# A change to a kernel

A Trainium2 kernel in Tile. Each change is traced through the code before it is run; then its result is given, and at the end why.

## The inputs

From the reference program:

~~~python
D_MODEL = 1024
BATCH = 1
SEQ = 128
DEPTH = 2
DEC_BATCH = 1
DEC_SEQ = 1024
PAST_LEN = 128
GRID_W = 64
MLA_HEADS = 8
Q_LORA = 256
KV_LORA = 128
QK_NOPE = 64
QK_ROPE = 32
V_HEAD = 64
QK_HEAD = QK_NOPE + QK_ROPE
MLA_W = MLA_HEADS * V_HEAD
CONV_W = 256
CONV_GROUPS = 4
RET_HEADS = 4
RET_DK = 64
RET_DV = 64
RET_W = RET_HEADS * RET_DV
RET_CHUNK = 128
MIX_W = MLA_W + CONV_W + RET_W
IN_COLS = Q_LORA + KV_LORA + QK_ROPE + 3 * CONV_W + 2 * RET_HEADS * RET_DK + 2 * RET_W
FFN_HIDDEN = ((8 * D_MODEL // 3 + 255) // 256) * 256
Q_BLOCK = 128
ROPE_THETA = 10000.0
EPS = 1e-6
kernel_name = "hybrid_mla_conv_retention_dit_step"
_drawn_inputs = setup_inputs
def setup_inputs(seed: int = 0) -> dict:
    key = jax.random.key(seed)
    ks = jax.random.split(key, 25)
    f32 = jnp.float32
    def nrm(k, shape, scale=1.0):
        return jax.random.normal(k, shape, f32) * scale
    def gain(k, shape):
        return 1.0 + 0.05 * jax.random.normal(k, shape, f32)
    p = 1.0 - jnp.power(2.0, -5.0 - jnp.arange(RET_HEADS, dtype=f32))
    decay_logit = jnp.log(p) - jnp.log1p(-p)
    return {
        "x_prompt": nrm(ks[0], (BATCH, SEQ, D_MODEL)),
        "x_sample": nrm(ks[1], (DEC_BATCH, DEC_SEQ, D_MODEL)),
        "cache_ckv": nrm(ks[2], (DEC_BATCH, DEPTH, PAST_LEN, KV_LORA)),
        "cache_kpe": nrm(ks[3], (DEC_BATCH, DEPTH, PAST_LEN, QK_ROPE)),
        "state_ret": nrm(ks[4], (DEC_BATCH, DEPTH, 2, RET_HEADS, RET_DK, RET_DV), 0.1),
        "c": nrm(ks[5], (DEC_BATCH, D_MODEL)),
        "c_ctx": nrm(ks[6], (D_MODEL,)),
        "ada_w": nrm(ks[7], (DEPTH, D_MODEL, 6 * D_MODEL), 0.3 * D_MODEL ** -0.5),
        "ada_b": nrm(ks[8], (DEPTH, 6 * D_MODEL), 0.01),
        "norm1_g": gain(ks[9], (DEPTH, D_MODEL)),
        "norm2_g": gain(ks[10], (DEPTH, D_MODEL)),
        "w_in": nrm(ks[11], (DEPTH, D_MODEL, IN_COLS), D_MODEL ** -0.5),
        "q_norm_g": gain(ks[12], (DEPTH, Q_LORA)),
        "kv_norm_g": gain(ks[13], (DEPTH, KV_LORA)),
        "w_q_up": nrm(ks[14], (DEPTH, Q_LORA, MLA_HEADS * QK_HEAD), Q_LORA ** -0.5),
        "w_kv_up": nrm(ks[15], (DEPTH, KV_LORA, MLA_HEADS * (QK_NOPE + V_HEAD)), KV_LORA ** -0.5),
        "q_head_norm_g": gain(ks[16], (DEPTH, QK_HEAD)),
        "k_head_norm_g": gain(ks[17], (DEPTH, QK_HEAD)),
        "conv_w": nrm(ks[18], (DEPTH, 3, CONV_W), 3 ** -0.5),
        "ret_decay_fwd": decay_logit[None, :] + nrm(ks[19], (DEPTH, RET_HEADS), 0.1),
        "ret_decay_bwd": decay_logit[None, :] + nrm(ks[20], (DEPTH, RET_HEADS), 0.1),
        "w_o": nrm(ks[21], (DEPTH, MIX_W, D_MODEL), MIX_W ** -0.5),
        "w_ffn_gate": nrm(ks[22], (DEPTH, D_MODEL, FFN_HIDDEN), D_MODEL ** -0.5),
        "w_ffn_up": nrm(ks[23], (DEPTH, D_MODEL, FFN_HIDDEN), D_MODEL ** -0.5),
        "w_ffn_down": nrm(ks[24], (DEPTH, FFN_HIDDEN, D_MODEL), FFN_HIDDEN ** -0.5),
    }
def setup_inputs(seed=0):
    import zlib
    import numpy as np
    out = dict(_drawn_inputs(seed))
    spreads = {}
    factors = {'cache_ckv': 8.0,
     'cache_kpe': 8.0,
     'state_ret': 8.0,
     'norm2_g': 4.689,
     'q_norm_g': 8.0,
     'q_head_norm_g': 8.0,
     'k_head_norm_g': 8.0}
    for name, (base, spread) in spreads.items():
        noise = np.random.default_rng([zlib.crc32(name.encode()), seed]).standard_normal(out[name].shape)
        drawn = base * np.exp(spread * noise) if base else spread * noise
        out[name] = __import__('jax').numpy.asarray(drawn.astype(out[name].dtype))
    for name, factor in factors.items():
        out[name] = (out[name] * factor).astype(out[name].dtype)
    return out
~~~

## The kernel

This version passes the check below. Parts that the changes do not touch are left out, as marked.

~~~python
from contextlib import ExitStack
import concourse.bass as bass
import concourse.tile as tile
from concourse import mybir
from concourse._compat import with_exitstack
F32 = mybir.dt.float32
F32R = mybir.dt.float32r
AF = mybir.ActivationFunctionType
ALU = mybir.AluOpType
AX = mybir.AxisListType
P = 128
L = 2
KD = 8
T = 1152
CH = 384
ORDER = (1, 2, 0)
HW = 288
HORDER = (1, 0)
NTT = 9
# ... lines 20 to 25 stand in the diff
IN_FM = ["rk0", "rk1", "rq0", "rq1", "rg0", "rg1", "q0", "q1", "kv",
         "gc0", "xi0", "gb0", "gc1", "xi1", "gb1"]
MAGIC = 0x5F3759DF
CT, CM, CB, RX = 0.7, 1.4, 0.7, 0.5
RA, RB, LEAD, GAP = 1.3, 0.7, 14, 5
def segs(c):
    if c == 0:
        return [(0, 128, 0), (128, 384, 1)]
    return [(c * CH, (c + 1) * CH, 1)]
def span(c):
    return (c * CH, CH) if isinstance(c, int) else c
def subs(w):
    return [min(o, w - P) for o in range(0, w, P)]
COLS = [[[(0, 64, 0, 0), (128, 352, 64, 1)], [(64, 128, 0, 0), (352, 576, 64, 1)]],
        [[(576, 864, 0, 1)], [(864, 1152, 0, 1)]]]
NSP = [[(0, 352), (352, 224)], [(576, 288), (864, 288)]]
class Net:
    def __init__(self, ctx, tc, a, o):
        self.tc, self.nc, self.a, self.o = tc, tc.nc, a, o
        pool = lambda n, **k: ctx.enter_context(tc.tile_pool(name=n, **k))
# ... lines 46 to 52 stand in the diff
        self.n = 0
        self.after = None
        self.fin = None
        self.ready = []
    def _nm(self, s):
        self.n += 1
        return f"{s}_{self.n}"
    def S(self, name, shape=(P, T), dt=F32):
        return self.sp.tile(list(shape), dt, tag="S", name=self._nm(name))
    def Tt(self, name, shape=(P, CH), dt=F32):
        return self.tp.tile(list(shape), dt, tag="T", name=self._nm(name))
    def sm(self, name, shape, dt=F32, bufs=2):
        return self.mp.tile(list(shape), dt, tag=name, name=self._nm(name), bufs=bufs)
    def C(self, name, shape, dt=F32):
        return self.cp.tile(list(shape), dt, tag=name, name=self._nm(name))
    def mm(self, shape=(P, CH)):
        return self.pm.tile(list(shape), F32, tag="mm", name=self._nm("mm"))
    def ax(self, shape=(P, 512)):
        return self.px.tile(list(shape), F32, tag="ax", name=self._nm("ax"))
    def order(self):
        q = []
# ... lines 74 to 86 stand in the diff
        a = self.a
        k, l = key[0], key[1]
        if k == "in":
            return a["w_in_fm"][l, key[2]], 1024
        if k == "woa":
# ... lines 92 to 109 stand in the diff
        for i in shape[1:]:
            n *= i
        names = "abc"[:len(shape) - 1]
        t = self.W()[:, :n]
        return t.rearrange(f"p ({' '.join(names)}) -> p {' '.join(names)}", **dict(zip(names[1:], shape[2:])))
# ... lines 115 to 142 stand in the diff
        with self.tc.issue_after(self.after):
            return self.nc.sync.dma_start(out=dst, in_=src)
    def W(self, dt=F32):
        return self.wp.tile([P, 1024], dt, tag="W", name=self._nm("W"), bufs=NW)
    def hilo(self, raw, hi, lo):
        self.nc.scalar.copy(hi, raw)
        self.nc.gpsimd.tensor_tensor(lo, raw, hi.bitcast(F32), op=ALU.subtract)
        return hi, lo
    def get(self, key, ahead=1):
        while not self.ready or (len(self.ready) <= ahead and self.qpos < len(self.queue)):
            self.prep_next()
        k, got = self.ready.pop(0)
        assert k == key, (k, key)
        return got
    def mm3(self, ps, terms, first=True, last=True):
        n = len(terms)
        for i, (wh, wl, xh, xl) in enumerate(terms):
            self.nc.tensor.matmul(ps, wh, xh, start=first and i == 0, stop=False)
            self.nc.tensor.matmul(ps, wh, xl, start=False, stop=False)
            self.nc.tensor.matmul(ps, wl, xh, start=False, stop=last and i == n - 1)
    def rsq(self, ms, shape):
        V = self.nc.vector
        y, t = self.sm("rsy", shape), self.sm("rst", shape)
        yi = y.bitcast(mybir.dt.int32)
        V.tensor_scalar(yi, ms.bitcast(mybir.dt.int32), 1, None, ALU.logical_shift_right)
        V.tensor_scalar(yi, yi, -1, MAGIC, ALU.mult, ALU.add)
        for _ in range(3):
            V.tensor_tensor(t, y, y, op=ALU.mult)
            V.scalar_tensor_tensor(t, t, -0.5, ms, ALU.mult, ALU.mult)
            V.scalar_tensor_tensor(y, t, 1.5, y, ALU.add, ALU.mult)
        return y
    def rms_cols(self, sqs, inv, heads=1):
        pc = self.ax((P, 3, heads))
        if heads == 1:
            for i, sq in enumerate(sqs):
                self.rms_sum(pc, sq, i == 0, i == len(sqs) - 1)
        else:
            for j in range(3):
                for i, sq in enumerate(sqs):
                    self.nc.tensor.matmul(pc[:, j, :], sq[:, j * P:(j + 1) * P], self.bsel,
                                          start=(i == 0), stop=(i == len(sqs) - 1))
        return self.rms_bcast(pc, inv)
    def rms_sum(self, pc, sq, first, last, t0=0):
        pc = pc.rearrange("p a b -> p (a b)")
        ss = subs(sq.shape[1])
        for j, o in enumerate(ss):
            self.nc.tensor.matmul(pc, sq[:, o:o + P], self.unit[:, t0 + j, :pc.shape[1]],
                                  start=first and j == 0, stop=last and j == len(ss) - 1)
    def rms_bcast(self, pc, inv):
        return self.rms_rows(self.rms_rsq(pc, inv), pc.shape[2])
    def rms_rsq(self, pc, inv):
        n = pc.shape[1] * pc.shape[2]
        ms = self.sm("rsm", (P, n))
        self.nc.vector.tensor_scalar(ms, pc.rearrange("p a b -> p (a b)"), inv, EPS, ALU.mult, ALU.add)
        return self.rsq(ms, (P, n))
    def rms_rows(self, y, heads=1, width=CH):
        nc = self.nc
        R = self.ax()[:, :width]
        if heads == 1:
            for j, o in enumerate(subs(width)):
                nc.tensor.matmul(R[:, o:o + P], y[:, j:j + 1].to_broadcast([P, P]), self.ident,
                                 start=True, stop=True)
            return R
        w = P // heads
        for j in range(3):
            for e in range(heads):
                i = j * heads + e
                nc.tensor.matmul(R[e * w:(e + 1) * w, j * P:(j + 1) * P], y[:, i:i + 1].to_broadcast([P, w]),
                                 self.ident, start=True, stop=True)
        return R
# ... lines 213 to 218 left out
        self.unit = self.C("unit", (P, 9, 9))
# ... lines 220 to 240 left out
    def ada_work(self, l, gs, slots=False):
        nc = self.nc
        for g in gs:
            ps = self.ax()
            for k in range(KD):
                ws = []
# ... lines 247 to 268 left out
        o, _ = VEC["sel"]
# ... lines 270 to 282 left out
    def ada_half(self, e, ks):
        nc = self.nc
        ws = []
# ... lines 286 to 289 left out
        self.after = i.ins
        return ws
    def ada_half_mm(self, ps, ws, ks=range(KD)):
# ... lines 293 to 297 left out
    def ada_half_cols(self, e, ps):
# ... lines 299 to 301 left out
        o, _ = VEC["sel2"]
# ... lines 303 to 307 left out
        hs = slice(4 * e, 4 * e + 4)
# ... lines 309 to 313 left out
    def tick(self, n=1):
        for _ in range(n):
            next(self.side, None)
    def norm_alloc(self, n=KD):
        hi = [self.S("hh", dt=F32R) for _ in range(n)]
        lo = [self.S("hl", dt=F32R) for _ in range(n)]
# ... lines 320 to 322 left out
        for _ in self.norm_sq_steps(x, c, out, engs):
            pass
        return out[0]
    def norm_sq_steps(self, x, c, out, engs=None):
        nc = self.nc
        t0, w = span(c)
        s = slice(t0, t0 + w)
        sqs = []
        for k in range(KD):
            t = self.Tt("sq", (P, w))
            nc.scalar.activation(t, x[k][:, s], AF.Square)
            if k < 2:
                sqs.append(t)
            else:
                (engs or (nc.vector, nc.gpsimd))[k % 2].tensor_tensor(sqs[k % 2], sqs[k % 2], t, op=ALU.add)
            if k == KD - 1:
                nc.vector.tensor_tensor(sqs[0], sqs[0], sqs[1], op=ALU.add)
                out.append(sqs[0])
            yield
    def norm_sum(self, sq):
        pc = self.ax((P, len(subs(sq.shape[1])), 1))
        self.rms_sum(pc, sq, True, True)
        return pc
# ... lines 346 to 349 left out
    def norm_apply(self, *args):
        for _ in self.norm_apply_steps(*args):
            pass
    def norm_apply_steps(self, l, w, x, h, c, y, ks=range(KD)):
        nc = self.nc
        s = slice(c * CH, (c + 1) * CH)
        for k in ks:
            t = self.Tt("xn")
            lo = h[1][k]
            for t0, t1, i in segs(c):
                A, B = self.ab[l][:, w, k, i:i + 1], self.mod[l][:, 3 * w, k, i:i + 1]
                r = slice(t0 - c * CH, t1 - c * CH)
                d = slice(t0, t1)
                nc.vector.scalar_tensor_tensor(t[:, r], x[k][:, d], A, y[:, r], ALU.mult, ALU.mult)
                nc.scalar.activation(h[0][k][:, d], t[:, r], AF.Identity, bias=B)
                if k % 2:
                    nc.scalar.activation(t[:, r], t[:, r], AF.Identity, bias=B)
                else:
                    nc.vector.scalar_tensor_tensor(lo[:, d], t[:, r], B, h[0][k][:, d].bitcast(F32), ALU.add, ALU.subtract)
            if k % 2:
                nc.gpsimd.tensor_tensor(lo[:, s], t, h[0][k][:, s].bitcast(F32), op=ALU.subtract)
            yield
    def fm(self, w, x, nk, c, ps, k0=0, k1=None):
# ... lines 373 to 382 left out
        V = nc.vector
        V.tensor_scalar(A, x, -1.0, None, ALU.mult)
        V.tensor_tensor(A, A, x, op=ALU.max)
# ... lines 386 to 389 left out
        V.tensor_tensor(Cc, Cc, Dd, op=ALU.mult)
        for _ in range(3):
# ... lines 392 to 394 left out
        V.tensor_tensor(Cc, Cc, Dd, op=ALU.mult)
        V.tensor_tensor(Dd, Cc, Cc, op=ALU.mult)
# ... lines 397 to 400 left out
        V.tensor_tensor(E, E, Cc, op=ALU.mult)
# ... lines 402 to 423 left out
        o, _ = VEC["kidx"]
# ... lines 425 to 431 left out
    def retention(self, l, rq, rk, rv, rg, mix):
# ... lines 433 to 475 left out
        for c in range(3):
            n0 = max(3 * c, 1)
# ... lines 478 to 508 left out
            cs = slice(c * CH, (c + 1) * CH)
            for p in range(2):
                sq = self.Tt("rsq")
# ... lines 512 to 518 left out
    def in_start(self, l):
        nc, a = self.nc, self.a
        R = {}
        tw = R["tw"] = []
        for k0 in range(0, KD, 3):
            n = min(3, KD - k0)
            view = lambda t: t[:, :n * 288].rearrange("p (a b) -> p a b", a=n)
            raw, hi, lo = view(self.W()), view(self.W(F32R)), view(self.W(F32R))
            nc.sync.dma_start(out=raw, in_=a["w_in_tm"][l, :, k0:k0 + n, :])
            tw.append(self.hilo(raw, hi, lo))
        kpe = R["kpe"] = self.sm("kpe", (P, 10, 32), bufs=1)
        nc.sync.dma_start(out=kpe[:, 9, :], in_=a["kpe_ctx"][l])
        rvt = [self.S("rv", (P, 9, P)) for _ in range(2)]
        R["rvt"] = rvt
        R["rv"] = lambda n, h: rvt[h // 2][:, n, h % 2 * 64:h % 2 * 64 + 64]
        return R
# ... lines 535 to 561 left out
    def in_first(self, x, ya, R, load_x):
# ... lines 563 to 575 left out
        for n, ps in zip(tms, pt):
            self._tm(ps, h, sl(n), R["tw"], half[0])
        for _ in range(2):
            self.rk_tiles(0, R)
        pr = [self.ax()[:, :CH] for _ in range(2)]
        sb = self.norm_sq(x, b, [nc.vector] * 2)
        self.fm(R["wrk"][0], h, KD, a, pr[0], 0, 4)
        yb = self.rms_rsq(self.norm_sum(sb), 1.0 / 1024)
        self.fm(R["wrk"][1], h, KD, a, pr[1], 0, 4)
        yb = self.rms_rows(yb)
# ... lines 586 to 598 left out
        for n, ps in zip(tms, pt):
            self._tm(ps, h, sl(n), R["tw"], half[1])
            self.tm_out(R, n, ps)
        sc = self.norm_sq(x, c)
        head = lambda c, i: self.in_chunk(0, h, R, c, i)
# ... lines 604 to 612 left out
    def in_proj(self, l, h, R, ticks):
# ... lines 614 to 622 left out
        yc = {}
        for i in range(2, len(IN_FM)):
# ... lines 625 to 639 left out
            for c in range(3):
                cs = slice(c * CH, (c + 1) * CH)
# ... lines 642 to 696 left out
    def _tm(self, ps, h, s, tw, ks=range(KD)):
# ... lines 698 to 703 left out
    def conv_u(self, gc, u, ps, c):
        cs = slice(c * CH, (c + 1) * CH)
# ... lines 706 to 708 left out
        o, _ = VEC["conv"]
# ... lines 710 to 715 left out
        self.nc.scalar.activation(hi, ps, AF.Copy, scale=g)
        self.nc.vector.scalar_tensor_tensor(lo, ps, g, hi.bitcast(F32), ALU.mult, ALU.subtract)
    def lat_sum(self, ps, pc, first, last, t0, more=None):
        sq = self.Tt("lsq")
# ... lines 720 to 723 left out
    def kv_scale(self, l, R, pc):
# ... lines 725 to 731 left out
        y2 = R["kvs2"] = self.sm("kvs2", (P, 10), bufs=1)
        nc.vector.tensor_tensor(y2, ys, ys, op=ALU.mult)
# ... lines 734 to 738 left out
    def mla_tables(self, l, R):
        nc, a = self.nc, self.a
        raw = self.Tt("cctx", (P, P))
# ... lines 742 to 744 left out
        nc.vector.tensor_tensor(cl, raw, ch.bitcast(F32), op=ALU.subtract)
        R["cctx"] = (ch, cl)
        cs = self.Tt("cossin", (P, 2, 8, 16))
        nc.sync.dma_start(out=cs, in_=a["rope"])
        o, _ = VEC["grope"]
# ... lines 750 to 762 left out
        nc.vector.reduce_sum(sk, t, axis=AX.X)
# ... lines 764 to 784 left out
    def pair_weights(self, l, p, R):
        if ("w", p) not in R:
            raw = self.W()[:, :640]
# ... lines 788 to 791 left out
    def pair_prep(self, l, p, R):
# ... lines 793 to 803 left out
        ssq = self.sm("ssq", (P, 4, 10))
# ... lines 805 to 810 left out
        for t in range(10):
# ... lines 812 to 831 left out
            sq = self.Tt("sqj", (P, 2, 96))
# ... lines 833 to 838 left out
        V = nc.vector
# ... lines 840 to 846 left out
        for b in range(2):
            self.rope(q[b][:, :, :, 64:96], R["rtab"][:, :, 4 * b:4 * b + 4])
            t0, n = 1 + 4 * b, 4 + b
# ... lines 850 to 863 left out
        nc, V = self.nc, self.nc.vector
        pr, prv, r = R["pr", p]
        at = self.attn_tile(p, R)
# ... lines 867 to 879 left out
        ps = self.ax((P, 2, P))
# ... lines 881 to 883 left out
        V.reduce_max(m, ps, axis=AX.X)
# ... lines 885 to 905 left out
        o, _ = VEC["ghead"]
# ... lines 907 to 913 left out
        for src, hi, lo, g, nt in ((k, kh, kl, gk, 9), (q, qh, ql, gq, 8)):
# ... lines 915 to 935 left out
        nc.vector.reduce_max(mn, mx, axis=AX.X)
# ... lines 937 to 939 left out
        o, _ = VEC["eye8"]
# ... lines 941 to 992 left out
        at = self.attn_tile(h // 2, R)
        b = 64 * (h % 2)
        pd = self.ax()
        for qc in range(2):
# ... lines 997 to 1003 left out
        for qc in range(2):
# ... lines 1005 to 1009 left out
    def attention(self, l, R, x):
# ... lines 1011 to 1031 left out
        hs, ps = heads(), pairs()
# ... lines 1033 to 1056 left out
        for _ in ps:
            pass
    def mix_load(self, mix, js, A):
        for j in js:
            while mix[j] is None:
                yield
            raw = self.S("mr")
            self.nc.sync.dma_start(out=raw, in_=mix[j])
            hi, lo = self.S("mh", dt=F32R), self.S("ml", dt=F32R)
            for c in range(3):
                s = slice(c * CH, (c + 1) * CH)
                self.nc.scalar.copy(hi[:, s], raw[:, s])
                self.nc.vector.tensor_tensor(lo[:, s], raw[:, s], hi[:, s].bitcast(F32), op=ALU.subtract)
            A[0].append(hi)
            A[1].append(lo)
            yield
    def resid(self, x, m, ps, l, j, c):
        for t0, t1, i in segs(c):
            self.nc.vector.scalar_tensor_tensor(
                x[m][:, t0:t1], ps[:, t0 - c * CH:t1 - c * CH], self.mod[l][:, j, m, i:i + 1], x[m][:, t0:t1],
                ALU.mult, ALU.add)
    def w_o(self, l, R, x):
        A = R["A"]
        for m in range(KD):
            w = self.get(("woa", l, m))
            for c in range(3):
                ps = self.mm()
                self.fm(w, A, 6, c, ps)
                self.resid(x, m, ps, l, 2, c)
                self.finish()
        last = []
        for t in (R["attn", 2], R["attn", 3]):
            hi, lo = self.S("mh", dt=F32R), self.S("ml", dt=F32R)
            for c in range(3):
                s = slice(c * CH, (c + 1) * CH)
                self.nc.scalar.copy(hi[:, s], t[:, s])
                self.nc.vector.tensor_tensor(lo[:, s], t[:, s], hi[:, s].bitcast(F32), op=ALU.subtract)
            last.append((hi, lo))
        ws = [self.get(("wob", l, j), ahead=0) for j in range(2)]
        return lambda H: self.rows_tail(l, 2, x, H, [(ws, lambda jj, c, H: tuple(
            t[:, H * 2 * HW + c * HW:H * 2 * HW + (c + 1) * HW] for t in last[jj]))], False)
    def resid_half(self, x, m, ps, l, j, H, c, paired):
        if paired:
            cols = COLS[H][c]
        else:
            a = 2 * HW * H + HW * c
            cols = [(0, P, 0, 0), (P, HW, P, 1)] if a == 0 else [(a, a + HW, 0, 1)]
        for t0, t1, p0, i in cols:
            self.nc.vector.scalar_tensor_tensor(
                x[m][:, t0:t1], ps[:, p0:p0 + t1 - t0], self.mod[l][:, j, m, i:i + 1], x[m][:, t0:t1],
                ALU.mult, ALU.add)
    def rows_tail(self, l, j, x, H, groups, paired, out=None):
        for gi, (ws, act) in enumerate(groups):
            for m in range(KD):
                d = slice(m * P, (m + 1) * P)
                for c in range(2):
                    ps = self.mm((P, HW))
                    terms = []
                    for jj, w in enumerate(ws):
                        xh, xl = act(jj, c, H)
                        terms.append((w[0][:, d], w[1][:, d], xh, xl))
                    self.mm3(ps, terms)
                    self.resid_half(x, m, ps, l, j, H, c, paired)
                if out is not None and gi == len(groups) - 1:
                    s = slice(2 * HW * H, 2 * HW * (H + 1))
                    self.nc.sync.dma_start(out=out[:, m, s], in_=x[m][:, s])
# ... lines 1123 to 1156 stand in the diff
            yield
    def half_rsq(self, H, sqs):
        out = []
        for n, sq in enumerate(sqs):
            y = self.rms_rsq(self.norm_sum(sq), 1.0 / 1024)
            k = self.sm(f"yh{H}{n}", (P, 3), bufs=1)
            self.nc.vector.tensor_copy(k[:, :y.shape[1]], y)
            out.append(k)
        return out
    def half_apply(self, l, x, H, ys, h):
        nc = self.nc
        R = [self.rms_rows(y, 1, w) for y, (_, w) in zip(ys, NSP[H])]
        ab, mod = self.ab[l][:, 1], self.mod[l][:, 3]
        for kp in range(4):
            b = self.S("hb", (P, 4, HW))
            for e in range(2):
                k = kp + 4 * e
                for c in range(2):
                    for t0, t1, p0, i in COLS[H][c]:
                        n = 0 if t1 <= NSP[H][1][0] else 1
                        o = t0 - NSP[H][n][0]
                        nc.vector.scalar_tensor_tensor(b[:, (1 - c, 2 + c)[e], p0:p0 + t1 - t0], x[k][:, t0:t1],
                                                       ab[:, k, i:i + 1], R[n][:, o:o + t1 - t0], ALU.mult, ALU.mult)
                v = b[:, 2 * e:2 * e + 2]
                for lo, hi, i in ((0, 64, 0), (64, HW, 1)) if H == 0 else ((0, HW, 1),):
                    nc.scalar.activation(v[:, :, lo:hi], v[:, :, lo:hi], AF.Identity, bias=mod[:, k, i:i + 1])
            t = self.S("ht", (P, 4, HW))
            B12, B11, B21, B22 = (b[:, i] for i in range(4))
            V = nc.vector
            V.tensor_tensor(t[:, 0], B12, B11, op=ALU.subtract)
            V.tensor_tensor(t[:, 1], B22, t[:, 0], op=ALU.subtract)
            V.tensor_tensor(t[:, 2], B22, B12, op=ALU.subtract)
            V.tensor_tensor(t[:, 3], B21, t[:, 1], op=ALU.subtract)
            th, tl = self.hilo(t, self.S("hth", (P, 4, HW), F32R), self.S("htl", (P, 4, HW), F32R))
            if kp % 2 == 0:
                X, Y, Z = (self.S(n, (P, 4, HW), F32R) for n in ("hx", "hy", "hz"))
# ... lines 1193 to 1197 left out
            for i0, i1, hi, lo in cuts:
                nc.scalar.copy(hi, b[:, i0:i1])
                V.tensor_tensor(lo, b[:, i0:i1], hi.bitcast(F32), op=ALU.subtract)
            ops = {f"T{i + 1}": (th[:, i], tl[:, i]) for i in range(4)}
            for n, (xh, ih), (xl, il) in zip(("B11", "B21", "B22"), bh, bl):
                ops[n] = (xh[:, ih], xl[:, il])
            h.append(ops)
            yield
    def gate_up(self, W, h, first=False):
# ... lines 1207 to 1213 stand in the diff
        def p7(ps):
            add(t7, u2, ps)
            add(c22, t5, ps)
        todo = [("A11", "B11", p1), ("A12", "B21", lambda ps: add(c11, m1, ps)), ("S2", "T2", lambda ps: add(u2, m1, ps)),
                ("S1", "T1", lambda ps: add(t5, u2, ps)), ("S3", "T3", p7), ("S4", "B22", lambda ps: add(c12, t5, ps)),
                ("A22", "T4", lambda ps: add(c21, t7, ps))]
        n = 4 if first else 1
        for i0 in [0] + list(range(n, 7)):
            some = todo[i0:i0 + (n if i0 == 0 else 1)]
            ps = [(self.mm if (i0 + i) % 2 else self.ax)((P, HW)) for i in range(len(some))]
            for k in range(4):
                d = slice(k * P, (k + 1) * P)
                for p, (a, b, _) in zip(ps, some):
# ... lines 1227 to 1268 stand in the diff
        for _ in ga:
# ... lines 1270 to 1297 stand in the diff
        self.consts()
        self.ada_start()
        x = [self.S("x") for _ in range(KD)]
        def load_x(c):
            s = slice(c * CH, (c + 1) * CH)
            for k in range(KD):
                self.load(x[k][:, s], a["xT"][:, k, s])
        load_x(ORDER[0])
        self.side = iter(())
        y = self.norm_scale(self.norm_sq(x, ORDER[0]))
        ya = self.S("ya", (P, CH))
        nc.scalar.copy(ya, y)
        w0 = self.ada_half(0, range(4))
        self.R = self.in_start(0)
# ... lines 1312 to 1315 left out
        tail = None
        spill = a["xT"]
        for l in range(L):
            if l == 0:
                self.side = self.ada_work(0, (1, 2))
            else:
                for _ in self.side:
                    pass
            R = self.R
            R["rk"] = []
            if l == 0:
                h = self.in_first(x, ya, R, load_x)
            else:
                h = self.norm_alloc()
                self.boundary(tail, l, x, h, lambda c, i: self.in_chunk(l, h, R, c, i))
                spill = self.tc.dram_tile([P, KD, T], F32, name="xspill")
                for k in range(KD):
                    nc.sync.dma_start(out=spill[:, k, :], in_=x[k])
            self.after = None
            self.in_proj(l, h, R, 2 if l == 0 else 0)
            for _ in self.side:
                pass
            self.attention(l, R, x)
# ... lines 1339 to 1345 stand in the diff
      ("conv", 6, L), ("decay", 8, L), ("ada_b", 48, L), ("cond", 16, 1), ("sel", 8, 1), ("sel2", 4, 1), ("kidx", 2, 1), ("eye8", 8, 1)]
VEC, _o = {}, 0
for _n, _c, _k in _W:
    VEC[_n] = (_o, _c)
    _o += _c * _k
NVEC = _o
@with_exitstack
def trunk(ctx: ExitStack, tc: tile.TileContext, a, o):
    Net(ctx, tc, a, o).run()
def host_arrays(i):
    import numpy as np
    g = {k: np.asarray(v) for k, v in i.items()}
    out = {}
    def cont(x):
        return np.ascontiguousarray(x)
    def ktiles(w):
        return w.reshape(w.shape[0] // P, P, w.shape[1]).transpose(1, 0, 2)
    xs = np.concatenate([g["x_prompt"][0], g["x_sample"][0]], axis=0)
    out["xT"] = cont(xs.T.reshape(KD, P, T).transpose(1, 0, 2))
    perm = np.concatenate([np.arange(0, 8), np.arange(16, 24), np.arange(8, 16), np.arange(24, 32)])
# ... lines 1366 to 1368 left out
    out["w_in_fm"] = cont(np.stack([np.stack([ktiles(w[l][:, off[n]:off[n] + P]).reshape(P, KD * P) for n in IN_FM])
                                    for l in range(L)]))
    tmc = np.concatenate([384 + perm, np.arange(1696, 1952)])
    out["w_in_tm"] = cont(np.stack([ktiles(w[l][:, tmc]) for l in range(L)]))
    hperm = np.concatenate([np.arange(64), 64 + perm])
    qkv = []
    for l in range(L):
        row = []
        for p in range(4):
            cq = np.concatenate([(2 * p + j) * 96 + hperm for j in range(2)])
            ck = np.concatenate([(2 * p + j) * 128 + np.arange(64) for j in range(2)]
                                + [(2 * p + j) * 128 + 64 + np.arange(64) for j in range(2)])
            row.append(np.concatenate([ktiles(g["w_q_up"][l][:, cq]).reshape(P, 384), g["w_kv_up"][l][:, ck]], axis=1))
        qkv.append(np.stack(row))
    out["w_qkv"] = cont(np.stack(qkv))
    rows = np.concatenate([np.arange(512, 768), np.arange(768, 1024), np.arange(0, 256)])
    out["w_oa"] = cont(np.stack([np.stack([ktiles(g["w_o"][l][rows][:, m * P:(m + 1) * P]).reshape(P, 6 * P)
                                           for m in range(KD)]) for l in range(L)]))
    out["w_ob"] = cont(g["w_o"][:, 256:512, :].reshape(L, 2, P, 1024))
    for n in ("gate", "up"):
# ... lines 1389 to 1395 stand in the diff
    out["state_ret"] = cont(g["state_ret"][0].transpose(0, 1, 3, 2, 4))
    f32 = np.float32
    cols = []
    def cl(x, n):
        cols.append(x.reshape(L * n, P).T)
    cl(g["norm1_g"], 8)
    cl(g["norm2_g"], 8)
    cl(g["q_norm_g"], 2)
    cl(g["kv_norm_g"], 1)
    gh = np.ones((P, L, 2), f32)
    gh[0:64, :, 0] = g["q_head_norm_g"][:, 0:64].T
    gh[0:64, :, 1] = g["k_head_norm_g"][:, 0:64].T
    cols.append(gh.reshape(P, L * 2))
    gr = np.stack([g["q_head_norm_g"][:, 64 + perm], g["k_head_norm_g"][:, 64 + perm]], axis=1)
    cols.append(np.broadcast_to(gr.reshape(1, L * 64), (P, L * 64)))
    cols.append(g["conv_w"].reshape(L, 3, 2, P).transpose(3, 0, 1, 2).reshape(P, L * 6))
    dec = np.stack([g["ret_decay_fwd"], g["ret_decay_bwd"]], axis=1)
    cols.append(np.broadcast_to(dec.reshape(1, L * 8), (P, L * 8)))
    cols.append(g["ada_b"].reshape(L * 48, P).T)
    cols.append(np.stack([g["c_ctx"], g["c"][0]]).reshape(2, KD, P).transpose(2, 1, 0).reshape(P, 16))
    sel = np.zeros((P, 8), f32)
    for j in range(8):
        sel[32 * (j // 2) + j % 2, j] = 1.0
    cols.append(sel)
    cols.append(sel[:, 0:4] + sel[:, 4:8])
    idx = np.arange(P, dtype=f32)
    cols.append(np.stack([127 - idx, idx], axis=1))
    eye = np.zeros((P, 8), f32)
    eye[:8] = np.eye(8, dtype=f32)
    cols.append(eye)
    out["vecs"] = cont(np.concatenate(cols, axis=1))
    out["ident"] = np.eye(P, dtype=f32)
    kk, qq = idx[:, None], idx[None, :]
    out["ret_tab"] = cont(np.stack([np.abs(qq - kk), (qq >= kk).astype(f32), (kk >= qq).astype(f32),
                                    np.broadcast_to(qq + 1, (P, P)), np.broadcast_to(128 - qq, (P, P))],
                                   axis=1).astype(f32))
    pos = np.arange(1024)
    freqs = np.power(f32(10000.0), -np.arange(0, 16, 2, dtype=f32) / f32(16))
    ang = np.concatenate([(pos // 64).astype(f32)[:, None] * freqs, (pos % 64).astype(f32)[:, None] * freqs], axis=1)
    ang = ang.reshape(8, P, 16).transpose(1, 0, 2)
    out["rope"] = cont(np.stack([np.cos(ang), np.sin(ang)], axis=1).astype(f32))
    return out
_OUTS = {"yT": (P, KD, T), "ckv": (L, P, P), "kpe": (L, P, 32), "state": (L, P, 4, 64)}
def kernel(**inputs):
# ... lines 1440 to 1442 left out
    from concourse.bass_utils import run_bass_kernel_spmd as _run
# ... lines 1444 to 1455 left out
    inv = _np.concatenate([_np.arange(0, 8), _np.arange(16, 24), _np.arange(8, 16), _np.arange(24, 32)])
# ... lines 1457 to 1461 left out
~~~

## The check

Each version is built for the chip and then run in the instruction-level simulator with its race detector on. The run must end, and the outputs must be finite and agree with the reference within bounds. A version can fail by a data race, a semaphore race, a deadlock, NaN or inf, wrong values, a read of memory that it has not written, or a refusal by the build. The simulator fills memory that was never written with NaN and refuses most reads of bytes that still belong to an earlier tile. Tile gives a tile its slot at its first write; tiles of one tag take their slots in the order in which the code first writes them, while other ready work may be reordered; a deadlock over slots is found when the kernel is built. The race detector takes semaphore waits and drains, with what follows from them, as order. Queue order serves between TensorE's matmuls and transposes, except in the row-tile case below; on another engine it does not order a compute instruction's write after an earlier compute instruction's read, whatever the distance. It also counts as data races, when nothing orders them, two engines on one PSUM bank and 32-partition quadrant, reads included; two matmuls from different row tiles of one tiling mode into one bank and quadrant; and two Pool instructions in which different Q7 cores both read or both write the same 16 partitions, the cores being counted from each operand's start partition. A wait on an engine's compute instruction covers its earlier compute instructions. Most reads of SBUF or PSUM bytes last written under another tensor's name are refused, padding included.

## Change 1, to the kernel above

~~~diff
--- before.py
+++ after.py
@@ -20,6 +20,8 @@
 NH = 8
 HID = 22
 NP = HID // 2
+DOWN = ((2, 3, 4, 5, 6), (7, 8, 9, 10, 11), (12, 13, 14, 15), (16, 17, 18, 19, 20), (21, 0, 1))
+CORD = (2, 1, 0)
 EPS = 1e-6
 SCALE = 96.0 ** -0.5
 NS, NW = 32, 12
@@ -46,7 +48,7 @@
         self.cp = pool("const", bufs=1)
         self.sp = pool("slots", bufs=NS)
         self.wp = pool("weights", bufs=2)
-        self.tp = pool("temps", bufs=9)
+        self.tp = pool("temps", bufs=8)
         self.mp = pool("small", bufs=2)
         self.pm = pool("ps_mm", bufs=3, space=bass.MemoryType.PSUM)
         self.px = pool("ps_ax", bufs=5, space=bass.MemoryType.PSUM)
@@ -74,13 +76,7 @@
         for l in range(L):
             q += [("in", l, i) for i in range(len(IN_FM))]
             q += [("woa", l, m) for m in range(8)] + [("wob", l, j) for j in range(2)]
-            for H in HORDER:
-                for p in range(NP):
-                    q += [("unit", l, H, "gate", p)]
-                    if 0 < p < NP - 1:
-                        q += [("dn", l, H, p - 1)]
-                    q += [("unit", l, H, "up", p)]
-                q += [("dn", l, H, NP - 2), ("dn", l, H, NP - 1)]
+            q += [("dn", l, g, m) for g in list(range(len(DOWN))) + [len(DOWN) - 1] for m in range(KD)]
         self.queue = q
         self.qpos = 0
     def wsrc(self, key):
@@ -92,18 +88,17 @@
             return a["w_oa"][l, key[2]], 768
         if k == "wob":
             return a["w_ob"][l, key[2]], 1024
+        if k == "dn":
+            n = len(DOWN[key[2]]) * P
+            c = sum(map(len, DOWN[:key[2]])) * KD * P + key[3] * n
+            return a["w_down"][l, :, c:c + n], n
         raise KeyError(key)
     def prep_next(self):
         if self.qpos >= len(self.queue):
             return
         key = self.queue[self.qpos]
         self.qpos += 1
-        if key[0] == "unit":
-            got = self.prep_unit(key[1], key[3], key[4])
-        elif key[0] == "dn":
-            got = [self.split(self.a["w_down"][key[1], 2 * key[3] + j], 1024) for j in range(2)]
-        else:
-            got = self.split(*self.wsrc(key))
+        got = self.split(*self.wsrc(key))
         self.ready.append((key, got))
     def Wv(self, shape):
         n = 1
@@ -115,28 +110,38 @@
     def split(self, src, n):
         raw = self.W()[:, :n]
         self.load(raw, src)
+        if n <= 512:
+            w = self.W(F32R)
+            return self.hilo(raw, w[:, :n], w[:, 512:512 + n])
         return self.hilo(raw, self.W(F32R)[:, :n], self.W(F32R)[:, :n])
-    def prep_unit(self, l, name, p):
+    def prep_unit(self, l, name, p, W):
         V = self.nc.vector
-        r1, r2 = (self.S("raw", (P, 1024)) for _ in range(2))
-        for j, r in enumerate((r1, r2)):
-            self.load(r, self.a["w_" + name][l, 2 * p + j])
-        a, b = slice(0, 512), slice(512, 1024)
-        s1, s2, s3, s4 = (self.Tt("ws", (P, 512)) for _ in range(4))
-        V.tensor_tensor(s1, r2[:, a], r2[:, b], op=ALU.add)
-        V.tensor_tensor(s2, s1, r1[:, a], op=ALU.subtract)
-        V.tensor_tensor(s3, r1[:, a], r2[:, a], op=ALU.subtract)
-        V.tensor_tensor(s4, r1[:, b], s2, op=ALU.subtract)
-        W = {}
-        hi, lo = self.hilo(r1, self.W(F32R), self.W(F32R))
-        W["A11"], W["A12"] = (hi[:, a], lo[:, a]), (hi[:, b], lo[:, b])
-        for n1, n2, x1, x2 in (("S1", "S2", s1, s2), ("S3", "S4", s3, s4)):
-            hi, lo = self.W(F32R), self.W(F32R)
-            W[n2] = self.hilo(x2, hi[:, b], lo[:, b])
-            W[n1] = self.hilo(x1, hi[:, a], lo[:, a])
-        w = self.W(F32R)
-        W["A22"] = self.hilo(r2[:, b], w[:, a], w[:, b])
-        return W
+        t = lambda: self.Tt("r", (P, 512))
+        a1, b1, a2, b2 = (t() for _ in range(4))
+        for j, r in enumerate(((a1, b1), (a2, b2))):
+            for i in range(2):
+                self.load(r[i], self.a["w_" + name][l, 2 * p + j][:, 512 * i:512 * i + 512])
+        def op(n, raw):
+            w = self.W(F32R)
+            W[n] = self.hilo(raw, w[:, 0:512], w[:, 512:1024])
+        op("A11", a1)
+        yield
+        op("A12", b1)
+        yield
+        op("A22", b2)
+        V.tensor_tensor(b2, a2, b2, op=ALU.add)
+        yield
+        op("S1", b2)
+        V.tensor_tensor(a2, a1, a2, op=ALU.subtract)
+        yield
+        op("S3", a2)
+        V.tensor_tensor(b2, b2, a1, op=ALU.subtract)
+        yield
+        op("S2", b2)
+        V.tensor_tensor(b1, b1, b2, op=ALU.subtract)
+        yield
+        op("S4", b1)
+        yield
     def load(self, dst, src):
         if self.after is None:
             return self.nc.sync.dma_start(out=dst, in_=src)
@@ -1123,34 +1128,40 @@
                 yield
     def boundary(self, tail, l, x, h, head):
         inv = 1.0 / 1024
-        y2 = self.y2
-        n2 = self.norm_apply_steps(l, 0, x, h, 2, self.rms_rows(y2))
-        sb, sc = [], []
-        qb, qc = self.norm_sq_steps(x, 1, sb), self.norm_sq_steps(x, 0, sc)
-        for i, _ in enumerate(tail):
-            if i % 2:
-                next(n2, None)
-            if i >= KD:
-                next(qb, None)
-                next(qc, None)
-        for _ in n2:
+        a, b, c = CORD
+        sa, sb, sc = [], [], []
+        qa, qb, qc = (self.norm_sq_steps(x, i, o) for i, o in ((a, sa), (b, sb), (c, sc)))
+        na = iter(())
+        for i, m in tail:
+            if i == a:
+                next(qa)
+                continue
+            next(qb)
+            next(qc)
+            if m == 0:
+                y = self.rms_rsq(self.norm_sum(sa[0]), inv)
+            elif m == 1:
+                na = self.norm_apply_steps(l, 0, x, h, a, self.rms_rows(y))
+            else:
+                next(na)
+        for _ in na:
             pass
-        y1 = self.rms_rsq(self.norm_sum(sb[0]), inv)
-        head(2, 0)
-        y1 = self.rms_rows(y1)
-        head(2, 1)
-        self.norm_apply(l, 0, x, h, 1, y1)
-        head(2, 2)
-        y0 = self.rms_rsq(self.norm_sum(sc[0]), inv)
-        head(2, 3)
-        y0 = self.rms_rows(y0)
-        head(1, 0)
-        head(1, 1)
-        self.norm_apply(l, 0, x, h, 0, y0)
-        head(1, 2)
-        head(1, 3)
+        yb = self.rms_rsq(self.norm_sum(sb[0]), inv)
+        head(a, 0)
+        yb = self.rms_rows(yb)
+        head(a, 1)
+        self.norm_apply(l, 0, x, h, b, yb)
+        head(a, 2)
+        yc = self.rms_rsq(self.norm_sum(sc[0]), inv)
+        head(a, 3)
+        yc = self.rms_rows(yc)
+        head(b, 0)
+        head(b, 1)
+        self.norm_apply(l, 0, x, h, c, yc)
+        head(b, 2)
+        head(b, 3)
         for i in range(4):
-            head(0, i)
+            head(c, i)
     def half_sq(self, x, H, out):
         g = [self.norm_sq_steps(x, s, out) for s in NSP[H]]
         for _ in zip(*g):
@@ -1207,7 +1218,8 @@
         nc, V = self.nc, self.nc.vector
         out = self.S("gu", (P, 4, HW))
         c11, c12, c21, c22 = (out[:, i] for i in range(4))
-        m1, u2, t5, t7 = (self.Tt("u", (P, HW)) for _ in range(4))
+        u = [self.Tt("u", (P, 2, HW)) for _ in range(2)]
+        m1, u2, t5, t7 = (u[i // 2][:, i % 2] for i in range(4))
         add = lambda o, x, ps: V.tensor_tensor(o, x, ps, op=ALU.add)
         def p1(ps):
             nc.scalar.copy(m1, ps)
@@ -1227,42 +1239,113 @@
                     self.mm3(p, [(W[a][0][:, d], W[a][1][:, d], *h[k][b])], k == 0, k == 3)
             for p, (_, _, done) in zip(ps, some):
                 done(p)
-            self.tick()
-        return out
-    def mixer_half(self, l, x, H, h, out=None):
-        gs = {}
-        def group(p, ahead=1):
-            ws = self.get(("dn", l, H, p), ahead)
-            gh, gl = gs.pop(p)
-            return ws, lambda jj, c, H: (gh[:, 2 * jj + c], gl[:, 2 * jj + c])
-        for p in range(NP):
-            g = self.gate_up(self.get(("unit", l, H, "gate", p)), h, p == 0)
-            self.nc.scalar.activation(g, g, AF.Silu)
-            if 0 < p < NP - 1:
-                for _ in self.rows_tail(l, 5, x, H, [group(p - 1)], True):
+            for _ in some:
+                yield None
+        yield out
+    def hidden(self, l, hs, units, prep, beside, gd):
+        nc = self.nc
+        prods = [(u, n) for u in range(len(units)) for n in ("gate", "up")]
+        g = {}
+        for i, (u, n) in enumerate(prods):
+            p, halves = units[u]
+            W, nxt = prep[i][0], prep[i + 1][1] if i + 1 < len(prods) else iter(())
+            side = beside.get(u, iter(()))
+            t = 0
+            for _ in prep[i][1]:
+                pass
+            for H in halves:
+                for o in self.gate_up(W, hs[H], i == 0):
+                    if o is not None:
+                        break
+                    t += 1
+                    if t % len(halves) == 0:
+                        next(nxt, None)
+                    if t % 3 == 0 or u:
+                        next(side, None)
+                if n == "gate":
+                    nc.scalar.activation(o, o, AF.Silu)
+                    g[H] = o
+                    continue
+                v = g.pop(H)
+                for jj in range(2):
+                    s = slice(2 * jj, 2 * jj + 2)
+                    nc.vector.tensor_tensor(v[:, s], v[:, s], o[:, s], op=ALU.mult)
+                if p not in gd:
+                    gd[p] = self.tc.dram_tile([P, 2, T], F32, name=self._nm("gd"))
+                if H == 0:
+                    w = v.rearrange("p (j c) n -> p j c n", j=2)
+                    for t0, n0, p0 in ((0, 64, 0), (128, 224, 64)):
+                        for jj in range(2):
+                            d = gd[p][:, jj, t0:t0 + 2 * n0].rearrange("p (c n) -> p c n", c=2)
+                            nc.sync.dma_start(out=d, in_=w[:, jj, :, p0:p0 + n0])
+                else:
+                    nc.sync.dma_start(out=gd[p][:, :, 576:1152], in_=v.rearrange("p (j c) n -> p j (c n)", j=2))
+            if n == "up":
+                for _ in side:
                     pass
-            u = self.gate_up(self.get(("unit", l, H, "up", p)), h)
-            self.nc.vector.tensor_tensor(g, g, u, op=ALU.mult)
-            gs[p] = hi, lo = [self.S("gs", (P, 4, HW), F32R) for _ in range(2)]
-            self.nc.scalar.copy(hi, g)
-            self.nc.vector.tensor_tensor(lo, g, hi.bitcast(F32), op=ALU.subtract)
+            if i == len(prods) - 2:
+                self.prep_next()
+    def g_load(self, gd, tiles, out, chunks):
+        nc = self.nc
+        for t in tiles:
+            raw = self.S("gr")
+            nc.sync.dma_start(out=raw, in_=gd[t // 2][:, t % 2, :])
+            hi, lo = self.S("gh", dt=F32R), self.S("gl", dt=F32R)
+            out.append((hi, lo))
+            for s in [slice(c * CH, (c + 1) * CH) for c in chunks] or [slice(0, T)]:
+                nc.scalar.copy(hi[:, s], raw[:, s])
+                nc.vector.tensor_tensor(lo[:, s], raw[:, s], hi[:, s].bitcast(F32), op=ALU.subtract)
+            yield
+    def down(self, l, x, gd, first, out):
+        g = first
+        for gi in range(len(DOWN) - 1):
+            nxt = []
+            ld = self.g_load(gd, DOWN[gi + 1], nxt, ())
+            for m in range(KD):
+                w = self.get(("dn", l, gi, m), ahead=2)
+                for c in range(3):
+                    self.down_mm(l, x, w, g, m, c)
+                    self.tick(2)
+                next(ld, None)
+            for _ in ld:
+                pass
+            g = nxt
         def tail():
-            for p in (NP - 2, NP - 1):
-                yield from self.rows_tail(l, 5, x, H, [group(p)], True, out if p == NP - 1 else None)
+            for cs in (CORD[:1], CORD[1:]):
+                for m in range(KD):
+                    w = self.get(("dn", l, len(DOWN) - 1, m), ahead=1 if cs[0] == CORD[0] or m < KD - 2 else 0)
+                    for c in cs:
+                        self.down_mm(l, x, w, g, m, c)
+                        if out is not None:
+                            s = slice(c * CH, (c + 1) * CH)
+                            self.nc.sync.dma_start(out=out[:, m, s], in_=x[m][:, s])
+                    yield cs[0], m
         return tail()
+    def down_mm(self, l, x, w, g, m, c):
+        ps = self.mm()
+        s = slice(c * CH, (c + 1) * CH)
+        self.mm3(ps, [(w[0][:, j * P:(j + 1) * P], w[1][:, j * P:(j + 1) * P], hi[:, s], lo[:, s])
+                      for j, (hi, lo) in enumerate(g)])
+        self.resid(x, m, ps, l, 5, c)
     def mixer(self, l, x, o_tail):
         a, b = HORDER
-        out = self.o["yT"] if l == L - 1 else None
         sa, sb = [], []
         for _ in zip(o_tail(a), self.half_sq(x, a, sa)):
             pass
-        ha, hb = [], []
+        hs = {a: [], b: []}
         qb = self.half_sq(x, b, sb)
+        units = [(0, (a,))] + [(p, (a, b)) for p in range(1, NP)] + [(0, (b,))]
+        prep = []
+        for p, _ in units:
+            for n in ("gate", "up"):
+                W = {}
+                prep.append((W, self.prep_unit(l, n, p, W)))
         for m, _ in enumerate(o_tail(b)):
+            next(prep[0][1], None)
             if m == 1:
                 ya = self.half_rsq(a, sa)
             if m == 2:
-                ga = self.half_apply(l, x, a, ya, ha)
+                ga = self.half_apply(l, x, a, ya, hs[a])
             if m > 2:
                 next(ga, None)
             next(qb)
@@ -1270,28 +1353,20 @@
             pass
         for _ in qb:
             pass
+        yb = self.half_rsq(b, sb)
+        xd = self.tc.dram_tile([P, KD, T], F32, name=self._nm("xmid"))
+        for k in range(KD):
+            self.nc.sync.dma_start(out=xd[:, k, :], in_=x[k])
+        gd = {}
+        first = []
+        ld = self.g_load(gd, DOWN[0], first, CORD)
+        self.hidden(l, hs, units, prep, {0: self.half_apply(l, x, b, yb, hs[b]), len(units) - 1: ld}, gd)
+        x = [self.S("x") for _ in range(KD)]
+        for k in range(KD):
+            self.nc.sync.dma_start(out=x[k], in_=xd[:, k, :])
         if l + 1 < L:
             self.side = self.ada_work(l + 1, range(3))
-        yb = self.half_rsq(b, sb)
-        tail = self.mixer_half(l, x, a, ha, out)
-        gb = self.half_apply(l, x, b, yb, hb)
-        sq = []
-        q2 = self.norm_sq_steps(x, 2, sq) if l + 1 < L else iter(())
-        for i, _ in enumerate(tail):
-            if i % 4 == 0:
-                next(gb)
-            if i >= KD:
-                next(q2, None)
-        for _ in gb:
-            pass
-        if l + 1 < L:
-            y = self.rms_rsq(self.norm_sum(sq[0]), 1.0 / 1024)
-            self.y2 = self.sm("y2", (P, 3), bufs=1)
-            self.nc.vector.tensor_copy(self.y2, y)
-        tail = self.mixer_half(l, x, b, hb, out)
-        if l + 1 < L:
-            self.R = self.in_start(l + 1)
-        return tail
+        return x, self.down(l, x, gd, first, self.o["yT"] if l == L - 1 else None)
     def run(self):
         nc, a = self.nc, self.a
         self.order()
@@ -1339,7 +1414,9 @@
             x = [self.S("x") for _ in range(KD)]
             for k in range(KD):
                 nc.sync.dma_start(out=x[k], in_=spill[:, k, :])
-            tail = self.mixer(l, x, self.w_o(l, R, x))
+            x, tail = self.mixer(l, x, self.w_o(l, R, x))
+            if l + 1 < L:
+                self.R = self.in_start(l + 1)
         for _ in tail:
             pass
 _W = [("norm1", 8, L), ("norm2", 8, L), ("q_norm", 2, L), ("kv_norm", 1, L), ("ghead", 2, L), ("grope", 64, L),
@@ -1389,7 +1466,8 @@
         w = g["w_ffn_" + n]
         out["w_" + n] = cont(np.stack([np.stack([ktiles(w[l][:, t * P:(t + 1) * P]).reshape(P, KD * P)
                                                  for t in range(HID)]) for l in range(L)]))
-    out["w_down"] = cont(g["w_ffn_down"].reshape(L, HID, P, 1024))
+    wd = g["w_ffn_down"].reshape(L, HID, P, KD, P)
+    out["w_down"] = cont(np.concatenate([wd[:, list(t)].transpose(0, 2, 3, 1, 4).reshape(L, P, -1) for t in DOWN], axis=2))
     out["ada_w"] = cont(g["ada_w"].reshape(L, KD, P, 3, 4, 512).transpose(0, 3, 1, 2, 4, 5))
     out["ckv_ctx"] = cont(g["cache_ckv"][0].transpose(0, 2, 1))
     out["kpe_ctx"] = cont(g["cache_kpe"][0][:, :, perm])
~~~

### Trace

1. Hunks in order.
- Constants: `DOWN` (groups of 5, 5, 4, 5, 3 tiles) and `CORD`.
- Pool "temps" goes from 9 to 8 bufs.
- `order`, `wsrc` and `prep_next`: the unit keys go and "dn" keys become (l, g, m).
- `split`: n <= 512 packs hi and lo into one W tile.
- `prep_unit`: a generator with four T tiles and seven W tiles.
- `boundary`: all three norms now run beside the tail.
- `gate_up`: a generator with two T tiles of (2, HW).
- `hidden`, `g_load`, `down`, `down_mm`: gated products go through DRAM tiles `gd`, and the down projection runs per m and chunk.
- `mixer`: spills x to `xmid` and returns (x, tail).
- `run`: `in_start` moves out. Host: `w_down` is re-laid.

2. T bytes. The largest printed T tile was 512 floats, 2048 bytes, times 9 = 18432. The new largest is 2*288*4 = 2304, times 8 = 18432. There is no growth, and the y2 tag goes away.

3. Queue against gets. `order` emits g = 0,1,2,3,4,4 with m = 0..7. `down` takes gi 0..3, and `tail` takes group 4 twice. In `hidden`, `self.prep_next()` pulls ("dn", l, 0, 0), the next key, since both "wob" gets used ahead=0. At the end of the tail, ahead=1 at m=5 leaves m=6 ready, ahead=0 at m=6 leaves nothing, and m=7 loads only itself. The assert in `get` holds.

4. Weight layout. `wd[:, list(t)].transpose(0, 2, 3, 1, 4)` gives (L, P, KD, nt, P). The offset `sum(...)*KD*P + key[3]*n` with n = nt*P picks block m, and column j*P is tile DOWN[g][j]. `down_mm` pairs it with g[j], loaded from `gd[t // 2][:, t % 2, :]`. The indices agree.

5. Algebra in `prep_unit`. b2 = a2+b2 is the old s1, a2 = a1-a2 is s3, b2 = s1-a1 is s2, and b1 = b1-s2 is s4. Each raw is split before it is overwritten, and Tile orders those write-after-read pairs across ScalarE, Pool and VectorE.

6. Are all `gd` bytes written? For H=0, (0,64,0) fills columns 0:128 as c=0 at 0:64 and c=1 at 64:128. (128,224,64) fills 128:576, with c=0 at 128:352 and c=1 at 352:576. Both match `COLS[0]`. H=1 fills 576:1152 in steps of 288. Tile p=0 gets its a half in unit 0 and its b half in the last unit. DOWN[0] starts at tile 2, and tiles 0 and 1 stand in the last group, loaded after `hidden`. Each read follows its writes in code, and Tile tracks DRAM tiles.

7. T slots in `mixer`, second `o_tail`. m=0: `sa` holds 2, prep[0] takes 4 and qb k=0 takes 2, which makes 8. m=1: `half_rsq(a, sa)` precedes `next(qb)` and frees 2, then k=1 takes 2, so 8 again. m=2: the transient square needs a ninth slot, while a1, b1, a2, b2 and four sums are held. Is this a cycle?

8. The first one to go is a1, after `V.tensor_tensor(b2, b2, a1, ...)`, coded at m=4. That needs S1's split, the a2 subtraction and W tiles, but no new T tile. W holds 4 for the two "wob" pairs plus at most 7, so 11 of 12. None of those instructions reads a sum or a square. They are other ready work and can go ahead of the blocked square. After a1 frees, each transient is released by its own add, so one slot serves both generators. The wait is real but not circular.

9. W in `hidden`. With two halves, steps of the next product fall at t=2,4,6 with 7 held, giving 10. At t=8 A11 is finished, 6+4 = 10. Afterwards the current product drains faster. With one half and first=True, four products finish before four steps: 3+4. `prep_next` after product len-2 gives 7+3 = 10. It fits.

10. T in `hidden`: prep 4, u 2, the next u 2, so 8. `half_apply` and `g_load` take none.

11. S slots. Unit 0 starts with x 8 and hs[a] 14. Each kp writes b first, which frees x[kp] and x[kp+4], because `xmid` and the squares have already read them. Kp 2: x 2, hs[a] 14, hs[b] 7, new b,t,th,tl,X,Y 6, which is 29, and two "gu" make 31. It fits. Kp 3: 0+14+11+5+2 = 32. Middle units: 28 plus two gates and one up, 31. Last unit: hs[a] is dead, 14+2+10+1 = 27. `down`: x 8, g 10, next 10, raw 1, so 29.

12. Boundary. Yields (2, m) come after x[m] chunk 2 is final, and `next(qa)` squares it. In the second pass chunks 1 and 0 of x[m] are finished before qb and qc step m. Each generator has eight yields and is advanced eight times. na starts at m=1, six steps follow, and the rest drain. S during this: x 8, g 6, h up to 16, which is 30, and rv 2 make 32 even if all overlap. T: four sums, a square and an xn. Heads keep the order 2, 1, 0.

13. W around `in_start`: six held in tw, plus one-tile packed weights of group 4 and a raw. In-order first writes leave room, and the last gets prefetch no "in" weight.

14. PSUM. The first batch uses ax 2 and mm 2; `half_apply` holds two ax of five. `down_mm` uses mm only. Bank conflicts between engines are ordered by Tile. GpSimd touches only SBUF in `hilo`.

15. Does `half_apply` for b finish before unit 1 reads hs[b]? Steps come at t=3 and 6 of both products, and `for _ in side` at "up" closes it.

16. `ada_work` ticks: 4*8*3*2 = 192, and `for _ in self.side` drains the rest at the next layer. Its W or S use is left out. The T use of retention and attention, now with 8 slots, is left out too and cannot be counted.

17. Weighing. No printed line gives wrong values or an unwritten read. The riskiest new access is the transient square in the second `o_tail`, which needs a ninth T slot. It is closed by `V.tensor_tensor(b2, b2, a1, op=ALU.subtract)`, which depends on nothing behind it. The S pool at exactly 32 comes next, closed by b's reads releasing x. The residual risk is a slot deadlock in unseen T users. The forecast is a pass.

Verdict before the run: it passes the check (chance of passing: 74 in 100).

### Result

The version passed the check. It also gave the right result on a Trainium2 chip.

## Why change 1 passed

A near version deadlocked:

~~~text
DeadlockException: Deadlock detected!
Tile ssq_3110_18991 (needed by I-18992, InstMemset from kernel.py::810) is waiting for a slot of tag 'ssq' of pool 'small' (bufs=2); all of that tag's slots are held by ssq_2839_17468, ssq_2973_18384.
Tile r_1294_6902 (needed by I-6997, InstTensorTensor from kernel.py::131) is waiting for a slot of tag 'T' of pool 'temps' (bufs=8); all of that tag's slots are held by r_1290_6898, r_1291_6899, r_1292_6900, r_1293_6901, sq_1296_6910, sq_1297_6912, sq_1311_6976, sq_1312_6978.
If the tiles on a line above must be live at the same time, raise bufs= for their tag or give some of them another tag.
  line 1530, in kernel: with _tile.TileContext(nc) as tc:
~~~

From that version to this one:

~~~diff
--- before.py
+++ after.py
@@ -118,5 +118,5 @@
         V = self.nc.vector
         t = lambda: self.Tt("r", (P, 512))
-        a1, b1, a2, b2, s = (t() for _ in range(5))
+        a1, b1, a2, b2 = (t() for _ in range(4))
         for j, r in enumerate(((a1, b1), (a2, b2))):
             for i in range(2):
@@ -129,17 +129,17 @@
         op("A12", b1)
         yield
-        V.tensor_tensor(s, a2, b2, op=ALU.add)
-        op("S1", s)
+        op("A22", b2)
+        V.tensor_tensor(b2, a2, b2, op=ALU.add)
         yield
+        op("S1", b2)
         V.tensor_tensor(a2, a1, a2, op=ALU.subtract)
-        V.tensor_tensor(s, s, a1, op=ALU.subtract)
-        op("S2", s)
         yield
         op("S3", a2)
+        V.tensor_tensor(b2, b2, a1, op=ALU.subtract)
         yield
-        V.tensor_tensor(b1, b1, s, op=ALU.subtract)
+        op("S2", b2)
+        V.tensor_tensor(b1, b1, b2, op=ALU.subtract)
+        yield
         op("S4", b1)
-        yield
-        op("A22", b2)
         yield
     def load(self, dst, src):
~~~

The tightest place is tag "T" during the second `o_tail` in `mixer`. The four raw quarters of `prep[0]` and the four running square sums of `qb` fill all eight slots, and the transient square at m=2 needs a ninth.

What keeps it right is that `prep_unit` writes its sums in place, for example `V.tensor_tensor(b2, a2, b2, op=ALU.add)` after `op("A22", b2)`. It can run to `V.tensor_tensor(b2, b2, a1, op=ALU.subtract)`, the last use of a1, with no new T tile. It reads no square, so it can overtake the blocked square. The freed slot then serves every transient.

The near version took five tiles and first wrote `s` at m=2. Its message shows r_1294, needed by an InstTensorTensor, waiting while r_1290 to r_1293 and four sq tiles hold the tag. No raw could be released without `s`. The sums are finished only through later squares, whose first writes stand behind `s` in the tag's order. That closes the cycle.

The rule is the stated one: a slot is given at first write, in code order within a tag. The message names the holders. The ssq line is likely downstream, since the lines that differ touch no ssq tile.

The trace in hindsight. Steps 7 and 8 decided it: they counted eight held slots and found a1's release coded at m=4 without any new T tile. The message shows the same holders, four r and four sq. Steps 5, 8 and 1 each hold a wrong clause, and none changes the forecast. Step 5 says that each raw is split before it is overwritten, but a2 is never split: `V.tensor_tensor(a2, a1, a2, op=ALU.subtract)` overwrites it after its only other read, in the sum b2. Step 8 calls a1 the first to go, but the last use of a2, `op("S3", a2)`, is coded one line before that of a1, at the same m=4, and needs no new T tile either. Step 1 is too broad: beside the tail run the squares of all three chunks but only the apply of chunk 2, while those of chunks 1 and 0 follow it. Recounted: 18432 bytes before and after, W at 11 of 12 in the tail and 10 in `hidden`, S at 32 in unit 0, 192 ticks. Step 16 left the T use of retention and attention, and the W or S use of `ada_work`, to left-out lines. The pass settles that the build finds no slot deadlock there. The trace named no second fault.

To carry over. When a generator that holds several slots of a tag is interleaved with another user of that tag, count the holders at each first write. Then check that one holder can reach its last use without a new tile of that tag.
